# A change to a kernel

A Trainium2 kernel in raw Bass. Each change is traced through the code before it is run; then its result is given, and at the end why.

## The inputs

From the reference program:

~~~python
D_MODEL = 2048
BATCH = 1
SEQ = 256
DEPTH = 1
HEAD_DIM = 64
SWA_Q_HEADS = D_MODEL // (2 * HEAD_DIM)
SWA_KV_HEADS = max(1, SWA_Q_HEADS // 8)
SWA_GROUP = SWA_Q_HEADS // SWA_KV_HEADS
SWA_WINDOW = 128
SWA_BLOCK = 128
MOBA_HEADS = D_MODEL // (2 * HEAD_DIM)
MOBA_BLOCK = 256
MOBA_TOPK = 3
MOBA_Q_CHUNK = 32
N_HEADS = SWA_Q_HEADS + MOBA_HEADS
D_SWA = SWA_Q_HEADS * HEAD_DIM
D_SWA_KV = SWA_KV_HEADS * HEAD_DIM
D_MOBA = MOBA_HEADS * HEAD_DIM
D_MIX = D_SWA + D_MOBA
D_QKV = D_SWA + 2 * D_SWA_KV + 3 * D_MOBA
SPLIT_POINTS = [D_SWA, D_SWA + D_SWA_KV, D_SWA + 2 * D_SWA_KV,
                D_SWA + 2 * D_SWA_KV + D_MOBA, D_SWA + 2 * D_SWA_KV + 2 * D_MOBA]
REL_BUCKETS = 32
REL_MAX_DISTANCE = 2048
N_GROUPS = 4
EXPERTS_PER_GROUP = 8
N_EXPERTS = N_GROUPS * EXPERTS_PER_GROUP
D_EXPERT = 512
EXPERT_TOPK = 2
EPS = 1e-6
NEG = -1e30
SCALE = 1.0 / math.sqrt(HEAD_DIM)
kernel_name = 'hybrid_swa_sink_moba_hmoe_adaln'
_drawn_inputs = setup_inputs
def setup_inputs(seed: int = 0) -> dict:
    key = jax.random.key(seed)
    ks = jax.random.split(key, 20)
    def nrm(k, shape, scale):
        return jax.random.normal(k, shape, jnp.float32) * scale
    d = D_MODEL
    return {
        'x': nrm(ks[0], (BATCH, SEQ, d), 1.0),
        'c': nrm(ks[1], (BATCH, d), 1.0),
        'rel_bias': nrm(ks[2], (REL_BUCKETS, N_HEADS), 0.5),
        'w_ada': nrm(ks[3], (DEPTH, d, 6 * d), 0.5 * d ** -0.5),
        'b_ada': nrm(ks[4], (DEPTH, 6 * d), 0.1),
        'norm1_g': 1.0 + nrm(ks[5], (DEPTH, d), 0.02),
        'norm2_g': 1.0 + nrm(ks[6], (DEPTH, d), 0.02),
        'w_qkv': nrm(ks[7], (DEPTH, d, D_QKV), d ** -0.5),
        'attn_sinks': nrm(ks[8], (DEPTH, SWA_Q_HEADS), 0.5),
        'swa_out_g': 1.0 + nrm(ks[9], (DEPTH, D_SWA), 0.02),
        'moba_out_g': 1.0 + nrm(ks[10], (DEPTH, D_MOBA), 0.02),
        'w_o': nrm(ks[11], (DEPTH, D_MIX, d), D_MIX ** -0.5),
        'w_group': nrm(ks[12], (DEPTH, d, N_GROUPS), d ** -0.5),
        'b_group': nrm(ks[13], (DEPTH, N_GROUPS), 0.01),
        'w_expert_router': nrm(ks[14], (DEPTH, d, N_EXPERTS), d ** -0.5),
        'b_expert_router': nrm(ks[15], (DEPTH, N_EXPERTS), 0.01),
        'w_gate': nrm(ks[16], (DEPTH, N_EXPERTS, d, D_EXPERT), d ** -0.5),
        'w_up': nrm(ks[17], (DEPTH, N_EXPERTS, d, D_EXPERT), d ** -0.5),
        'w_down': nrm(ks[18], (DEPTH, N_EXPERTS, D_EXPERT, d), D_EXPERT ** -0.5),
        'final_g': 1.0 + nrm(ks[19], (d,), 0.02),
    }
def setup_inputs(seed=0):
    import zlib
    import numpy as np
    out = dict(_drawn_inputs(seed))
    spreads = {}
    factors = {'norm1_g': 6.597,
     'norm2_g': 4.979,
     'attn_sinks': 8.0,
     'swa_out_g': 8.0,
     'moba_out_g': 8.0,
     'b_group': 8.0,
     'b_expert_router': 27.238,
     'final_g': 8.372}
    for name, (base, spread) in spreads.items():
        noise = np.random.default_rng([zlib.crc32(name.encode()), seed]).standard_normal(out[name].shape)
        drawn = base * np.exp(spread * noise) if base else spread * noise
        out[name] = __import__('jax').numpy.asarray(drawn.astype(out[name].dtype))
    for name, factor in factors.items():
        out[name] = (out[name] * factor).astype(out[name].dtype)
    return out
~~~

## The kernel

This version passes the check below. Parts that the changes do not touch are left out, as marked.

~~~python
import math
from contextlib import ExitStack
import numpy as np
import concourse.bass as bass
from concourse import mybir
F32 = mybir.dt.float32
I32 = mybir.dt.int32
ALU = mybir.AluOpType
ACT = mybir.ActivationFunctionType
AX = mybir.AxisListType
P = 128
D = 2048
T = 256
H = T // P
KT = D // P
HD = 64
NHA, NHB = 16, 16
NH = NHA + NHB
KVA = 2
# ... lines 20 to 23 left out
E = G * EPG
# ... lines 25 to 31 left out
RING = 8
SLOT = 4096
CW = 256
FIRST = [0, 2, 6, 10, 14, 16]
# ... lines 36 to 38 left out
COLS = [0, (NHA + 2 * KVA) * HD, (NHA + 2 * KVA + NHB) * HD, (NHA + 2 * KVA + 2 * NHB) * HD]
PE0 = 16
HALF = D // 2
SH1, SC1, G1, SH2, SC2, G2 = range(6)
UL = 384
EXP_CHUNKS = 6
# ... lines 45 to 50 left out
    return np.where(n < exact, n, np.minimum(large, BUCKETS - 1))
GROUP = ([(0, k) for k in range(4)] + [(1, k) for k in range(4)] + [(0, 4), (0, 5)] + [(2, k) for k in range(4)]
         + [(1, 4), (1, 5)] + [(3, k) for k in range(4)] + [(2, 4), (2, 5), (3, 4), (3, 5)])
GU_AT = [GROUP.index((i, 0)) for i in range(4)]
# ... lines 55 to 61 stand in the diff
C_DG = C_IOTA + SLOTS
C_DE = C_DG + G
C_REV = C_DE + EPG
C_N = C_REV + P
# ... lines 66 to 99 left out
def stream_plan():
    order = []
    def add(kind, i, who, value):
        order.append((kind, i, sum(o[2] is not None for o in order) % RING, who, value))
# ... lines 104 to 115 left out
    def wo(g, half):
        if (g, half) == (0, 0):
            add("wo", (g, half), "pe", PE0)
# ... lines 119 to 187 left out
def layer_kernel(nc, x, c, rel_bias, w_ada, b_ada, norm1_g, norm2_g, w_qkv, attn_sinks, swa_out_g,
                 moba_out_g, w_o, w_group, b_group, w_router, b_router, w_gate, w_up, w_down,
                 final_g, cst_d, line_d, out):
    order, number, held, BEFORE, S0 = stream_plan()
# ... lines 192 to 198 left out
    down_v = w_down[0].rearrange("e (k p) n -> e p k n", p=P)
    u_scr = nc.dram_tensor("u_scr", [NH, UL], F32, kind="Internal").ap()
    m_scr = nc.dram_tensor("m_scr", [2 * KT, P], F32, kind="Internal").ap()
    with ExitStack() as ctx:
        def sb(name, n, dt=F32):
            return ctx.enter_context(nc.sbuf_tensor(name, [P, n], dt))
        def sem(name):
            return ctx.enter_context(nc.semaphore(name))
        ring = sb("ring", RING * SLOT)
        r12 = sb("r12", 2 * H * D + SLOTS)
        r1, r2 = r12[:, 0:H * D], r12[:, H * D:2 * H * D]
        r3 = sb("r3", H * D)
        W = sb("W", 7424)
# ... lines 212 to 215 left out
        idr = sb("idr", H * P)
# ... lines 217 to 219 left out
        PS = ctx.enter_context(nc.psum_tensor("PS", [P, 8, 512], F32))
        def slot(s):
            return ring[:, s * SLOT:(s + 1) * SLOT]
        def x_half(s, i):
            return slot(s)[:, i * D:(i + 1) * D].rearrange("p (h n) -> p h n", h=H)
# ... lines 225 to 242 left out
        acc_of = [W[:, 6400:6400 + HALF], W[:, 5376:5376 + HALF]]
        sums = [W[:, 4864:4864 + T], W[:, 1024:1024 + T]]
        rowsA = rowsB = idr[:, :]
# ... lines 246 to 259 left out
        yd = W[:, 0:D]
        EQ = W[:, 2048:2560].rearrange("p (h n) -> p h n", h=H)
        selg = W[:, 3584:4096].rearrange("p (h n) -> p h n", h=H)
# ... lines 263 to 268 stand in the diff
        iota_pairs = gysq[:, 0:PAIRS]
        brow = W[0:1, 0:D]
        selc = [W[:, T * h:T * (h + 1)] for h in range(H)]
        selr = [W[:, 4864:4864 + T], idr[:, :]]
# ... lines 273 to 283 left out
        at = [0]
        def small(n):
            at[0] += n
            assert at[0] <= 665
            return sm[:, at[0] - n:at[0]]
# ... lines 289 to 293 left out
        BA2 = sm[:, at[0] - 2 * KT:at[0]]
# ... lines 295 to 317 left out
        assert rt_at[0] <= 2688
        FG = (S0 + EXP_CHUNKS * E - RING) % RING
        fgb, sqr = slot(FG)[:, 0:D], r12[:, 0:512]
# ... lines 321 to 326 stand in the diff
        tx_ps, xT_ok, wo_half, wo_ps, x1T_ok, sqx_ok, sqs_ok = (
            sem(n) for n in ("tx_ps", "xT_ok", "wo_half", "wo_ps", "x1T_ok", "sqx_ok", "sqs_ok"))
        ss_ps, wrA_ok, bw_ok, bw_ps, ab2_ok, ab2_ps, abT_ok, ab_out, ab2_in = (
            sem(n) for n in ("ss_ps", "wrA_ok", "bw_ok", "bw_ps", "ab2_ok", "ab2_ps", "abT_ok", "ab_out", "ab2_in"))
        tk_ps, x1_ok, brow_in, bias_ok, fin_ps, fin_ok, ynA_ok, ynB_ok = (
            sem(n) for n in ("tk_ps", "x1_ok", "brow_in", "bias_ok", "fin_ps", "fin_ok", "ynA_ok", "ynB_ok"))
        u_ps, u_ok, u_out = sem("u_ps"), sem("u_ok"), sem("u_out")
        ss_ok, ms_ok, rt_ok, id_ok = sem("ss_ok"), sem("ms_ok"), sem("rt_ok"), sem("id_ok")
        tr_ps, tr_act = sem("tr_ps"), sem("tr_act")
        aff_act, aff_dve = sem("aff_act"), sem("aff_dve")
        silu_e, silu_c = sem("silu_e"), sem("silu_c")
        qkv_ok, kv_ps, kv_ok = sem("qkv_ok"), sem("kv_ps"), sem("kv_ok")
        s_ps, lg_ok, p_ok, ysq_ok = sem("s_ps"), sem("lg_ok"), sem("p_ok"), sem("ysq_ok")
        pn_ok, pt_ps, pt_ok, y_ps, y_ok, sq_ok, yss_ps = (sem("pn_ok"), sem("pt_ps"), sem("pt_ok"), sem("y_ps"),
                                                          sem("y_ok"), sem("sq_ok"), sem("yss_ps"))
        yms_ok, yrt_ok = sem("yms_ok"), sem("yrt_ok")
        rw_in, wr_pad = sem("rw_in"), sem("wr_pad")
        rl_ps, rl_ok, rt_ps, pos_ps, mem_ok, ge_in, ge_ok, e2_in, e2_ok = (
            sem("rl_ps"), sem("rl_ok"), sem("rt_ps"), sem("pos_ps"), sem("mem_ok"), sem("ge_in"),
            sem("ge_ok"), sem("e2_in"), sem("e2_ok"))
        routed = sem("routed")
        eq_ok, sel_ok = sem("eq_ok"), sem("sel_ok")
        ga_ps, hg_act, heads_ok, rest_ok = sem("ga_ps"), sem("hg_act"), sem("heads_ok"), sem("rest_ok")
        ex_ok, silu_st, hid_ok, hd_ps, hidT_ok = sem("ex_ok"), sem("silu_st"), sem("hid_ok"), sem("hd_ps"), sem("hidT_ok")
        st_ps, selT_ok, yd_ok, sc_ps, acc_ok = sem("st_ps"), sem("selT_ok"), sem("yd_ok"), sem("sc_ps"), sem("acc_ok")
        cnt_ps, cnt_ok, base_ps, base_ok, gat_ok, win_ok, pairs_in, pad_ok, shift_ok = (
            sem("cnt_ps"), sem("cnt_ok"), sem("base_ps"), sem("base_ok"), sem("gat_ok"), sem("win_ok"),
            sem("pairs_in"), sem("pad_ok"), sem("shift_ok"))
        fg_in = sem("fg_in")
        f_ms, f_rt, f_r, o_ok, o_out = (sem("f_ms"), sem("f_rt"),
                                                    sem("f_r"), sem("o_ok"), sem("o_out"))
        v_ch, a_ch = sem("v_ch"), sem("a_ch")
        def on_ring(eng, kind, i):
            s, _, value = number[kind, i]
            eng.wait_ge(landed[s], value)
            return slot(s)
# ... lines 363 to 387 left out
        def _(sp):
            sp.dma_start(cT, c[0].rearrange("(p t) -> p t", t=KT)).then_inc(c_in, 16)
            sp.dma_start(cst[:, :], cst_d[:, 0:C_N]).then_inc(cst_in, 16)
            def first_inputs():
                sp.dma_start(x0, x_v).then_inc(x_in, 16)
                sp.dma_start(vrow[0:KT, :], norm1_g[0].rearrange("(t p) -> t p", p=P)).then_inc(vrow_in, 16)
                for i, v in enumerate((swa_out_g, moba_out_g)):
                    sp.dma_start(vrow[KT + i * KT // 2:KT + (i + 1) * KT // 2, :],
                                 v[0].rearrange("(t p) -> t p", p=P)).then_inc(vrow_in, 16)
                sp.dma_start(vrow[2 * KT:7 * KT, :],
                             b_ada[0, 0:5 * D].rearrange("(t p) -> t p", p=P)).then_inc(vrow_in, 16)
                sp.dma_start(vrow[7 * KT:8 * KT, :], norm2_g[0].rearrange("(t p) -> t p", p=P)).then_inc(vrow_in, 16)
            def read_by(sp, who, value):
                sp.wait_ge({"pe": pe_chunk, "qkv": qb_ps, "rows": rows_ok, "bias": lg_ok, "x": tx_ps, "wo": wo_ps, "half": wo_half, "kv": kv_ps}[who], value)
            def load(s, turn, dst, src):
                if turn > 1:
                    read_by(sp, *held[s][turn - 2])
                sp.dma_start(dst, src).then_inc(landed[s], 16)
            def expert_chunk(e, k, s):
                if k < 4:
                    v = (gate_v, up_v)[k % 2]
# ... lines 409 to 425 stand in the diff
            def eight_heads(s, i):
                src = bass.AP(u_scr.tensor, u_scr.offset + i * 8 * UL, [[1, P], [UL, 8], [1, T]])
                dst = slot(s)[:, i % 2 * D:(i % 2 + 1) * D].rearrange("p (h k) -> p h k", h=8)
                sp.dma_start(dst, src).then_inc((landed[s], upper_in)[i % 2], 16)
            for kind, i, s, _, _ in order:
                if s is not None:
                    here, turn = slot(s), number[kind, i][1]
# ... lines 433 to 437 left out
                if kind == "rows" and i[0] < QU:
# ... lines 439 to 441 left out
                    for a in (SH1, SC1):
                        n0 = a * D + FIRST[u] * P
                        load(s, turn if a == SH1 else 1, rows4[:, :, a], ada_v[:, m * k:m * k + m, n0:n0 + n])
                elif kind == "rows":
                    u, k = i
                    pt_, half = HALVES[u - QU]
                    n0 = pt_ * D + half * HALF
                    load(s, turn, here.rearrange("p (t n) -> p t n", t=4), ada_v[:, 4 * k:4 * k + 4, n0:n0 + HALF])
                elif kind == "qkv":
# ... lines 451 to 453 left out
                    elif q == QN - 1:
                        n0 = COLS[k // 2] + 512 * (k % 2)
                        load(s, turn, here[:, 0:6 * 512].rearrange("p (t n) -> p t n", t=6), qkv_v[:, FIRST[q]:KT, n0:n0 + 512])
# ... lines 457 to 466 left out
                elif kind == "heads":
                    read_by(sp, *held[s][turn - 2])
                    sp.wait_ge(u_out, 16)
                    eight_heads(s, 0)
                    eight_heads(s, 1)
                elif kind == "late":
                    here = slot(number["qkv", (0, 1)][0]).rearrange("p (t n) -> p t n", t=2)
                    sp.dma_start(here[:, :, 1024:2048], qkv_v[:, 0:2, COLS[3]:COLS[3] + 1024]).then_inc(late_in, 16)
                elif (kind, i) == ("more", 0):
                    sp.wait_ge(lg_ok, 8)
                    eight_heads(number["heads", 0][0], 2)
                elif kind == "more":
                    s = number["heads", 0][0]
                    sp.wait_ge(lg_ok, 16)
                    eight_heads(s, 3)
                    for i in range(2):
                        sp.wait_ge(lg_ok, 8 * (i + 3))
                        sp.dma_start(x_half(s, i), x_v[:, :, i * HALF:(i + 1) * HALF]).then_inc((landed[s], upper_in)[i], 16)
# ... lines 485 to 488 left out
            for m in range(6, EXP_CHUNKS * E):
                expert_load(m)
            def final_gain():
                sp.dma_start(fgb, bass.AP(final_g.tensor, final_g.offset, [[0, P], [1, D]])).then_inc(fg_in, 16)
            sp.wait_ge(pe_chunk, PE0 + EXP_CHUNKS * E - RING + 1)
            final_gain()
            sp.wait_ge(routed, 1)
            n_over = sp.value_load(ovi[0:1, 0:1], min_val=0, max_val=1)
            with sp.If(n_over > 0):
                sp.wait_ge(fg_in, 16)
                with sp.Fori(1, ROUNDS) as r:
                    with sp.Fori(0, E // 4) as g:
                        for m in range(24):
                            sp.wait_ge(pe_chunk, PE0 + EXP_CHUNKS * E * r + 24 * g + m - RING + 1)
                            i, k = GROUP[m]
                            dst, src = expert_chunk(bass.ds(4 * g + i, 1), k, (S0 + m) % RING)
                            sp.dma_start(dst, src).then_inc(landed[(S0 + m) % RING], 16)
                sp.wait_ge(pe_chunk, PE0 + ROUNDS * EXP_CHUNKS * E)
                final_gain()
            for k in range(2 * H):
                h, n0 = k // 2, k % 2 * (D // 2)
                sp.wait_ge(o_ok, k + 1)
                sp.dma_start(out_v[:, h, n0:n0 + D // 2], acc[:, h, n0:n0 + D // 2]).then_inc(o_out, 16)
            sp.wait_ge(o_out, 16 * 2 * H)
        @block.gpsimd
        def _(pool):
# ... lines 515 to 549 left out
            pool.wait_ge(ab_out, 16)
            flat = m_scr.rearrange("(s t) p -> s (t p)", s=2)
            for i in range(2):
                pool.dma_start(BA2[:, KT * i:KT * (i + 1)], flat[i].rearrange("(p t) -> p t", t=KT)).then_inc(ab2_in, 16)
# ... lines 554 to 560 stand in the diff
            pool.wait_ge(pad_ok, 3)
            pool.wait_ge(base_ok, ROUNDS)
            pool.wait_ge(ga_ps, KT)
            pool.dma_start(brow, b_ada[0:1, G2 * D:(G2 + 1) * D]).then_inc(brow_in, 16)
# ... lines 565 to 568 left out
            with pool.Fori(1, E // 4) as g:
                windows(0, g)
            n_over = pool.value_load(ovi[0:1, 0:1], min_val=0, max_val=1)
            with pool.If(n_over > 0):
                with pool.Fori(1, ROUNDS) as r:
                    with pool.Fori(0, E // 4) as g:
                        windows(r, g)
        @block.scalar
        def _(act):
# ... lines 578 to 589 left out
            for i in range(KT // 2):
                act.wait_ge(tr_ps, i + 1)
                A.activation(hT[:, 2 * i:2 * i + 2, :], PS[:, i % 4, :].rearrange("p (k t) -> p k t", k=2),
                             ACT.Copy).then_inc(tr_act, 1)
# ... lines 594 to 601 left out
            for k in range(4):
                for b in range(4):
# ... lines 604 to 608 left out
                    if k < 2:
                        A.activation(query(k, b), backwards(ps), ACT.Copy, scale=-SCALE).then_inc(qkv_ok, 1)
                    elif k == 2:
                        act.wait_ge(pad_ok, 3)
                        A.activation(own_half(b, 0), half_rows(ps, 0), ACT.Copy)
                        A.activation(own_half(b, 1), half_rows(ps, 1), ACT.Copy).then_inc(qkv_ok, 1)
                    else:
                        A.activation(value(b), ps, ACT.Copy).then_inc(qkv_ok, 1)
# ... lines 617 to 622 left out
            for g in range(KVA):
                for r in range(2):
                    A.activation(kTa[64 * r:64 * r + 64, 2 * g + r, :], ps[64 * g:64 * g + 64, 0:T], ACT.Copy)
            A.activation(v_sb[:, :, 0:P], ps[:, T:2 * T].rearrange("p (h n) -> p h n", h=H), ACT.Copy).then_inc(kv_ok, 1)
# ... lines 627 to 636 left out
            def pt_evac(h):
# ... lines 638 to 640 left out
                A.activation(PT[:, h % 4, :], PS[:, 2 + h % 2, 0:384], ACT.Copy).then_inc(pt_ok, 1)
# ... lines 642 to 650 left out
            def x_evac(j):
                act.wait_ge(tx_ps, j + 1)
                A.activation(x1T[:, 2 * j:2 * j + 2, :], PS[:, (7, 1)[j % 2], :].rearrange("p (b t) -> p b t", b=2),
                             ACT.Copy).then_inc(xT_ok, 1)
# ... lines 655 to 680 left out
            A.activation(abT, PS[0:2 * KT, 5, 0:P], ACT.Copy).then_inc(abT_ok, 1)
            act.wait_ge(rl_ps, 1)
            A.activation(lgT, PS[:, 4, 0:T], ACT.Copy).then_inc(rl_ok, 1)
# ... lines 684 to 686 left out
            def tokens_evac(i):
                h, n0 = i // 4, i % 4 * 512
                act.wait_ge(tk_ps, i + 1)
                A.activation(x1[:, h, n0:n0 + 512], PS[:, i % 4, :], ACT.Copy).then_inc(x1_ok, 1)
# ... lines 691 to 697 left out
            A.activation(cntT, PS[0:E, 6, 0:P], ACT.Copy).then_inc(cnt_ok, 1)
# ... lines 699 to 706 left out
                             bias=B2[:, t:t + 1]).then_inc(hg_act, 1)
            act.wait_ge(fin_ps, 1)
            for b in range(4):
                A.activation(g2b[:, 512 * b:512 * b + 512], PS[:, 4 + b, :], ACT.Copy).then_inc(fin_ok, 1)
# ... lines 711 to 729 stand in the diff
                if rest:
                    for t in range(KT):
                        act.wait_ge(ga_ps, KT + t // 2 * 2 + 2)
                        A.activation(hTc[:, t, T:PAIRS], PS[:, 6 + t // 2 % 2, t % 2 * T:t % 2 * T + T], ACT.Identity,
                                     scale=A2[:, t:t + 1], bias=B2[:, t:t + 1]).then_inc(hg_act, 1)
                exp_gate(3)
# ... lines 736 to 743 stand in the diff
                with act.Fori(1, ROUNDS) as r:
                    with act.Fori(0, E // 4) as g:
                        expert_group(E // 4 * r + g)
                act.wait_ge(acc_ok, 4 * E * ROUNDS + 1)
            A.activation(dmy, dmy, ACT.Sqrt)
            def last_root(h):
                act.wait_ge(f_rt, h + 1)
                A.activation(rstd[:, h:h + 1], rstd[:, h:h + 1], ACT.Sqrt).then_inc(f_r, 1)
            for k, (h, ch) in enumerate(TAIL):
                act.wait_ge(acc_ok, 8 * (E // 2 - 1) + k + 2)
# ... lines 754 to 760 stand in the diff
            V = nc.vector
            link, mark = chain(dve, v_ch)
            def mean_sq(dst, src, n):
                link(V.tensor_scalar(dst, src, 1.0 / n, EPS, ALU.mult, ALU.add))
# ... lines 765 to 799 left out
            def columns(j):
                pt_, half = HALVES[j]
                n = SUM_NO[half_part(j)]
                dst = {G1: g1c, SC2: A2n, SH2: B2n}[pt_][:, 8 * half:8 * half + 8]
# ... lines 804 to 807 left out
                link(V.tensor_tensor(dst, wide[:, ::32], dst, ALU.add))
                if pt_ == SC2:
                    link(V.tensor_tensor(dst, dst, g2n[:, 8 * half:8 * half + 8], ALU.mult))
# ... lines 811 to 830 left out
            V.tensor_scalar(rstd, ssum, 1.0 / D, EPS, ALU.mult, ALU.add).then_inc(ms_ok, 1)
            dve.wait_ge(rt_ok, 1)
            link(V.reciprocal(rstd, rstd))
            for h in range(H):
                V.tensor_scalar(idr[:, h * P:(h + 1) * P], ident, rstd[:, h:h + 1], None, ALU.mult).then_inc(id_ok, 1)
# ... lines 836 to 954 left out
            for h in range(H):
                V.tensor_scalar(rstd[:, h:h + 1], PS[:, 3 + 4 * h, 0:1], 1.0 / D, EPS, ALU.mult, ALU.add).then_inc(ms_ok, 1)
# ... lines 957 to 1039 left out
            def choose(dst, n0, h, ok):
                pairs = iota_pairs[:, n0:n0 + T]
                link(V.tensor_scalar(dst, pairs, R_d1[:, h:h + 1], None, ALU.is_equal))
                link(V.scalar_tensor_tensor(dst, pairs, R_d2[:, h:h + 1], dst, ALU.is_equal, ALU.max))
                V.tensor_scalar(dst, dst, rstd[:, h:h + 1], None, ALU.mult).then_inc(ok, 1)
# ... lines 1045 to 1072 left out
            def acc_add(p):
                for k in range(2 * 4):
                    h, ch = k // 4, k % 4
                    dve.wait_ge(sc_ps, 8 * p + k + 1)
                    a = acc[:, h, 512 * ch:512 * ch + 512]
                    V.tensor_tensor(a, a, PS[:, 6 + k % 2, :], ALU.add).then_inc(acc_ok, 1)
            def silu_up(g, i):
                dve.wait_ge(ex_ok, 4 * g + i + 1)
                V.tensor_scalar_add(ex, ex, 1.0).then_inc(silu_st, 1)
                dve.wait_ge(silu_st, 12 * g + 3 * i + 1)
                V.reciprocal(ex, ex).then_inc(silu_st, 1)
                dve.wait_ge(silu_st, 12 * g + 3 * i + 2)
                V.tensor_tensor(ex, ex, PS[:, i % 2, 0:T], ALU.mult).then_inc(silu_st, 1)
                dve.wait_ge(silu_st, 12 * g + 3 * i + 3)
# ... lines 1087 to 1094 stand in the diff
                for q in range(2):
# ... lines 1096 to 1107 stand in the diff
                a = acc[:, h, 512 * ch:512 * ch + 512]
                V.tensor_tensor(a, a, PS[:, TAIL_BANK[k % 4], :], ALU.add).then_inc(acc_ok, 1)
            for _ in range(8):
                row()
# ... lines 1112 to 1114 left out
            V.tensor_tensor(g2b[0:1, :], g2b[0:1, :], brow, ALU.add).then_inc(bias_ok, 1)
            build_sel(0, 0)
            dve.wait_ge(fin_ok, 4)
            def expert_group(g, q, n, tail=False):
# ... lines 1119 to 1134 stand in the diff
                    result(q, 3)
                    acc_add(2 * q + 1)
            with dve.Fori(0, E // 4 - 1) as g:
                expert_group(g, g, g)
            n_over = dve.value_load(ovi[0:1, 0:1], min_val=0, max_val=1)
            expert_group(E // 4 - 1, E // 4 - 1, E // 4 - 1, tail=True)
            with dve.If(n_over > 0):
                with dve.Fori(1, ROUNDS) as r:
                    V.tensor_scalar(posx, posx, -float(SLOTS), None, ALU.add).then_inc(shift_ok, 1)
                    dve.wait_ge(shift_ok, r)
                    build_sel(0, (E // 4 + 1) * r)
                    with dve.Fori(0, E // 4) as g:
                        expert_group(g, E // 4 * r + g, (E // 4 + 1) * r + g)
# ... lines 1148 to 1154 stand in the diff
                n0 = HALF * i
                a = acc[:, h, n0:n0 + HALF]
                V.scalar_tensor_tensor(a, a, rstd[:, h:h + 1], fgb[:, n0:n0 + HALF], ALU.mult, ALU.mult).then_inc(o_ok, 1)
            last_mean(0)
# ... lines 1159 to 1168 left out
        def _(pe):
            mm = nc.tensor.matmul
            pe.wait_ge(line_in, 32)
            mm(PS[0:NH, 7, 0:UL], relb, line[:, 0:UL], start=True, stop=True).then_inc(u_ps, 1)
            def transposes():
                for i in range(KT // 2):
                    if i >= 4:
                        pe.wait_ge(tr_act, i - 3)
                    for r in range(2):
                        t = 2 * i + r
                        for h in range(H):
                            last = mm(PS[:, i % 4, r * T + h * P:r * T + (h + 1) * P],
                                      x0[:, h, t * P:(t + 1) * P], idr[:, h * P:(h + 1) * P], start=True, stop=True)
                    last.then_inc(tr_ps, 1)
            def keep_warm(bank, n):
                for _ in range(n):
                    mm(PS[:, bank, 0:T], ident, cst[:, 0:T], start=True, stop=True)
            pe.wait_ge(vrow_in, 80)
            pe.wait_ge(cst_in, 16)
            mm(PS[:, 5, 0:8 * KT], vrow, ident, start=True, stop=True).then_inc(vec_ps, 1)
            keep_warm(6, 5)
# ... lines 1190 to 1192 left out
            def column_sums(u):
# ... lines 1194 to 1198 left out
                for r in range(4):
                    last = mm(PS[32 * r:32 * r + 32, bank, 0:32 * m].rearrange("p (t i) -> p t i", t=m), ones[:, 0:32], by_row[:, r],
# ... lines 1201 to 1203 left out
            keep_warm(6, 4)
            pe.wait_ge(tr_act, KT // 2)
            def keys_values():
                w = on_ring(pe, "qkv", (QN, 0)).rearrange("p (t n) -> p t n", t=KT)
                for t in range(KT):
                    mm(PS[:, 6, 0:T], w[:, t, 0:P], hT[:, t, :], start=(t == 0), stop=(t == KT - 1))
                for h in range(H):
                    for t in range(KT):
                        last = mm(PS[:, 6, T + h * P:T + (h + 1) * P], hT[:, t, h * P:(h + 1) * P], w[:, t, P:2 * P],
                                  start=(t == 0), stop=(t == KT - 1))
                last.then_inc(kv_ps, 1)
            def scores(h):
# ... lines 1216 to 1222 left out
                mm(PS[:, h % 2, 0:T], qT[:, h // 2, P:T], k, start=True, stop=True)
                mm(PS[:, h % 2, T:384], qT[:, h // 2, 0:P], k[:, 0:P], start=True, stop=True).then_inc(s_ps, 1)
            def weights(q, k, b):
# ... lines 1226 to 1228 left out
                if q:
                    w, n0 = on_ring(pe, "qkv", (q, k)).rearrange("p (t n) -> p t n", t=4), 0
                else:
                    w, n0 = on_ring(pe, "qkv", (0, k // 2)).rearrange("p (t n) -> p t n", t=2), k % 2 * 1024
                return w, n0 + (256 * b if k < 3 else b // 2 * 512)
            for q in range(QN):
# ... lines 1235 to 1237 left out
                for k in range(4):
# ... lines 1239 to 1248 left out
                    for b in range(4):
# ... lines 1250 to 1261 left out
                        w, n0 = weights(q, k, b)
# ... lines 1263 to 1283 left out
            def values(b):
# ... lines 1285 to 1287 left out
                for (q0, pk, half, st, sp_) in ((P, 0, 0, True, False), (P, 1, 1, False, True), (0, 2, 0, True, True)):
                    for r in range(2):
                        h = 2 * b + r
                        n0 = (h // (NHA // KVA)) * HD if h < NHA else KVA * HD + (h - NHA) * HD
# ... lines 1292 to 1310 left out
            def square_sum(i):
                pe.wait_ge(sq_ok, KT // 2 * i + 1)
                pe.wait_ge(ysq_ok, (KT // 2 - 1) * (i + 1))
                mm(PS[:, 6, i * T:(i + 1) * T], ones, ysq[:, i * T:(i + 1) * T], start=True, stop=True).then_inc(yss_ps, 1)
# ... lines 1315 to 1328 left out
            for half in range(2):
                w = on_ring(pe, "wo", (0, half)).rearrange("p (t n) -> p t n", t=KT // 2)
                for b in range(4):
# ... lines 1332 to 1338 left out
                    elif b == 3:
                        last.then_inc(pe_chunk, PE0)
# ... lines 1341 to 1346 left out
            for g in range(1, 4):
                column_sums(half_part(2 + g))
                for half in range(2):
# ... lines 1350 to 1353 left out
                    for b in range(4):
                        if (g, half, b) == (3, 1, 3):
                            pe.wait_ge(bw_ok, 1)
                            mm(PS[:, 6, 0:NR], ones, bw, start=True, stop=True).then_inc(bw_ps, 1)
# ... lines 1358 to 1392 left out
            for h in range(H):
                last = mm(PS[:, 5, h * NR:(h + 1) * NR], lgT[:, h * P:(h + 1) * P], pick, start=True, stop=True)
# ... lines 1395 to 1399 left out
            keep_warm(4, 3)
            pe.wait_ge(mem_ok, 1)
            mm(PS[0:E, 6, 0:P], R_mem[:, 0], ones, start=True, stop=False)
            mm(PS[0:E, 6, 0:P], R_mem[:, 1], ones, start=False, stop=True).then_inc(cnt_ps, 1)
            mm(PS[:, 7, 0:E], tri, R_mem[:, 0], start=True, stop=True)
            mm(PS[:, 7, E:3 * E], ones, R_mem[:, 0].unsqueeze(1).to_broadcast([P, H, E]), start=True, stop=False)
            mm(PS[:, 7, E:2 * E], tri, R_mem[:, 1], start=False, stop=False)
            mm(PS[:, 7, 2 * E:3 * E], ones, R_mem[:, 1], start=False, stop=True).then_inc(pos_ps, 1)
            pe.wait_ge(cnt_ok, 1)
            pe.wait_ge(heads_ok, 5)
            mm(PS[:, 5, 0:2 * E], cntT, heads[:, 0:2 * E], start=True, stop=False)
            pe.wait_ge(cnt_ok, 2)
            mm(PS[:, 5, 0:2 * E], moreT, heads[:, 2 * E:4 * E], start=False, stop=True).then_inc(base_ps, 1)
# ... lines 1413 to 1415 left out
            def gather(t, h):
                return mm(PS[:, t % 4, 0:T], x1[:, h, t::KT], selc[h], start=(h == 0), stop=(h == H - 1))
            keep_warm(4, 3)
# ... lines 1419 to 1428 left out
            def gather_rest():
                pe.wait_ge(rest_ok, H)
                for t in range(KT):
                    if t >= 4 and t % 2 == 0:
                        pe.wait_ge(hg_act, KT + t - 2)
                    for h in range(H):
                        last = mm(PS[:, 6 + t // 2 % 2, t % 2 * T:t % 2 * T + T], x1[:, h, t::KT], selr[h],
                                  start=(h == 0), stop=(h == H - 1))
                    last.then_inc(ga_ps, 1)
            def chunk_at(g, m):
                s = (S0 + m) % RING
                pe.wait_ge(landed[s], BEFORE[s] + 16 * (1 + m // RING) + 48 * g)
                return s
            def scatter(p, more):
                pe.wait_ge(selT_ok, p + 1)
                pe.wait_ge(yd_ok, 4 * p + 4 + more)
                for k in range(8):
                    h, ch = k // 4, k % 4
                    pe.wait_ge(acc_ok, 8 * p + max(1, k))
                    mm(PS[:, 6 + k % 2, :], selT[:, h * P:(h + 1) * P], yd[:, 512 * ch:512 * ch + 512],
                       start=True, stop=True).then_inc(sc_ps, 1)
            def sel_transpose(p, pi):
                for h in range(H):
                    last = nc.tensor.transpose(PS[:, 2, h * P:(h + 1) * P], selg[:, h, pi * P:(pi + 1) * P], ident)
                last.then_inc(st_ps, 1)
            def first_gate_up():
                pe.wait_ge(hg_act, KT - 3)
                for half in range(2):
                    s = chunk_at(0, GU_AT[0] + 2 * half)
                    chunk_at(0, GU_AT[0] + 2 * half + 1)
                    w = ring[:, s * SLOT:(s + 2) * SLOT].rearrange("p (m t n) -> p m t n", m=2, n=FE)
                    for t in range(KT // 2):
# ... lines 1461 to 1463 left out
                            pe.wait_ge(win_ok, 1)
                        for j in range(2):
                            last = mm(PS[64 * j:64 * j + 64, 0, :].rearrange("p (m n) -> p m n", m=2),
# ... lines 1467 to 1477 stand in the diff
                        for j in range(2):
                            last = mm(PS[64 * j:64 * j + 64, i % 2, :].rearrange("p (m n) -> p m n", m=2),
                                      hE[i % 2][:, k], w[:, :, t, 256 * j:256 * j + 256],
                                      start=(k == 0), stop=(k == KT - 1))
                    last.then_inc(pe_chunk, 2)
                    if half == 0 and between:
                        between()
# ... lines 1485 to 1502 stand in the diff
                        pe.wait_ge(acc_ok, 8 * p + k)
                    mm(PS[:, TAIL_BANK[k % 4], :], selT[:, h * P:(h + 1) * P], yd[:, 512 * ch:512 * ch + 512],
                       start=True, stop=True).then_inc(sc_ps, 1)
            def expert_group(g, n, rest=False, tail=False, more=0, follow=True):
                def hid_transpose(i):
                    pe.wait_ge(hid_ok, 4 * g + i + 1)
# ... lines 1509 to 1515 stand in the diff
                        pe.wait_ge(selT_ok, 2 * g + 2)
                    if i == 0:
                        pe.wait_ge(fin_ok, 4)
# ... lines 1519 to 1525 stand in the diff
                                    ch = 2 * i2 + q
# ... lines 1527 to 1537 stand in the diff
                hid_transpose(2)
                if rest:
                    gather_rest()
                def first_scatter():
# ... lines 1542 to 1562 stand in the diff
                last = mm(PS[:, 4 + b, :], ones, g2b[:, 512 * b:512 * b + 512], start=True, stop=True)
            last.then_inc(fin_ps, 1)
            expert_group(0, 0, rest=True)
            with pe.Fori(1, E // 4 - 1) as g:
                expert_group(g, g)
            expert_group(E // 4 - 1, E // 4 - 1, tail=True)
            pe.wait_ge(routed, 1)
            n_over = pe.value_load(ovi[0:1, 0:1], min_val=0, max_val=1)
            with pe.If(n_over > 0):
                with pe.Fori(1, ROUNDS) as r:
                    gate_up(E // 4 * r, 0)
                    with pe.Fori(0, E // 4 - 1) as g:
                        expert_group(E // 4 * r + g, (E // 4 + 1) * r + g, more=2)
                    expert_group(E // 4 * r + E // 4 - 1, (E // 4 + 1) * r + E // 4 - 1, more=2, follow=False)
# ... lines 1577 to 1597 left out
~~~

## The check

Each version is built for the chip and then run in the instruction-level simulator with its race detector on. The run must end, and the outputs must be finite and agree with the reference within bounds. A version can fail by a data race, a semaphore race, a deadlock, NaN or inf, wrong values, a read of memory that it has not written, or a refusal by the build. The simulator fills memory that was never written with NaN and refuses most reads of bytes that still belong to an earlier tile.

## Change 1, to the kernel above

~~~diff
--- before.py
+++ after.py
@@ -55,7 +55,11 @@
 DN_AT = [GROUP.index((i, 4)) for i in range(4)]
 GU_END = [k + 4 for k in GU_AT]
 DN_END = [k + 2 for k in DN_AT]
-TAIL = [(0, 0), (0, 1), (1, 0), (1, 1), (0, 2), (0, 3), (1, 2), (1, 3)]
+LAST_GROUP = ([(0, k) for k in range(4)] + [(1, k) for k in range(4)] + [(0, 4), (0, 5), (1, 4), (1, 5)]
+              + [(2, k) for k in range(4)] + [(3, k) for k in range(4)] + [(2, 4), (2, 5), (3, 4), (3, 5)])
+LAST_GU_AT = [LAST_GROUP.index((i, 0)) for i in range(4)]
+LAST_DN_AT = [LAST_GROUP.index((i, 4)) for i in range(4)]
+TAIL = [(h, ch) for h in range(2) for ch in range(4)]
 TAIL_BANK = [6, 7, 4, 5]
 C_ID, C_TRI, C_ONE = 0, P, 2 * P
 C_IOTA = 3 * P
@@ -263,6 +267,7 @@
         selT = W[:, 4096:4352]
         ex, hid = [W[:, 4352 + T * i:4352 + T * (i + 1)] for i in range(2)]
         hidT = W[:, 5120:5376].rearrange("p (b n) -> p b n", b=2)
+        hidT_last = idr[:, :].rearrange("p (b n) -> p b n", b=2)
         g2b = W[:, 5376:5376 + D]
         junk = W[:, 0:D]
         hE = [v.rearrange("p (k n) -> p k n", n=SLOTS) for v in (gysq[:, :], W[:, 2560:3584])]
@@ -321,6 +326,7 @@
         x_in, cst_in, small_in, line_in = sem("x_in"), sem("cst_in"), sem("small_in"), sem("line_in")
         c_in, vrow_in, vec_ps, qb_ps = (sem(n) for n in ("c_in", "vrow_in", "vec_ps", "qb_ps"))
         landed = [sem(f"landed{s}") for s in range(RING)]
+        piece_in, piece_ps = sem("piece_in"), sem("piece_ps")
         upper_in, late_in = sem("upper_in"), sem("late_in")
         pe_chunk = sem("pe_chunk")
         ab_ok, rows_ok, sum_ps, sum_ok = sem("ab_ok"), sem("rows_ok"), sem("sum_ps"), sem("sum_ok")
@@ -409,17 +415,20 @@
                     t0 = (k // 2) * (KT // 2)
                     return (slot(s).rearrange("p (t n) -> p t n", n=FE), v[e, :, t0:t0 + KT // 2, :])
                 return (slot(s).rearrange("p (t n) -> p t n", n=D), down_v[e, :, 2 * (k - 4):2 * (k - 4) + 2, :])
-            def last_down(j, s):
-                return (slot(s).rearrange("p (t n) -> p t n", n=HALF), down_v[E - 1, :, :, HALF * j:HALF * (j + 1)])
+            def last_down(ch, s):
+                n0 = D * (ch % 2)
+                return (slot(s)[:, n0:n0 + D].rearrange("p (t n) -> p t n", n=512), down_v[E - 1, :, :, 512 * ch:512 * ch + 512])
             def expert_load(m):
                 if m < RING:
                     read_by(sp, *held[(S0 + m) % RING][-1])
                 else:
                     sp.wait_ge(pe_chunk, PE0 + m - RING + 1)
-                i, k = GROUP[m % 24]
+                i, k = (GROUP if m < EXP_CHUNKS * E - 24 else LAST_GROUP)[m % 24]
                 e = 4 * (m // 24) + i
                 if e == E - 1 and k >= 4:
-                    dst, src = last_down(k - 4, (S0 + m) % RING)
+                    dst, src = last_down(2 * (k - 4), (S0 + m) % RING)
+                    sp.dma_start(dst, src).then_inc(piece_in, 16)
+                    dst, src = last_down(2 * (k - 4) + 1, (S0 + m) % RING)
                 else:
                     dst, src = expert_chunk(e, k, (S0 + m) % RING)
                 sp.dma_start(dst, src).then_inc(landed[(S0 + m) % RING], 16)
@@ -554,7 +563,7 @@
             def windows(r, g):
                 for i in range(4):
                     first = pool.value_load(base_i[0:1, bass.ds(E * r + 4 * g + i, 1)], min_val=0, max_val=PAIRS)
-                    free = GU_END[i - 2] if i > 1 else GU_END[i + 2] - 24
+                    free = GU_END[i - 2] if i > 1 else max(GU_END[i + 2], LAST_GU_AT[i + 2] + 4) - 24
                     pool.wait_ge(pe_chunk, PE0 + EXP_CHUNKS * E * r + 24 * g + free)
                     span = bass.AP(hTc.tensor, hTc.offset + first, [list(hTc.ap[0]), [PAIRS, KT], [1, SLOTS]])
                     nc.gpsimd.tensor_copy(hE[i % 2], span).then_inc(win_ok, 1)
@@ -711,19 +720,28 @@
             def selT_evac(p):
                 act.wait_ge(st_ps, p + 1)
                 A.activation(selT, PS[:, 2, 0:T], ACT.Copy).then_inc(selT_ok, 1)
-            def expert_group(q, rest=False):
+            def expert_group(q, rest=False, tail=False):
                 def exp_gate(i):
-                    act.wait_ge(pe_chunk, PE0 + 24 * q + GU_END[i])
+                    act.wait_ge(pe_chunk, PE0 + 24 * q + (LAST_GU_AT[i] + 4 if tail else GU_END[i]))
                     if i:
                         act.wait_ge(hid_ok, 4 * q + i)
                     A.activation(ex, PS[:, i % 2, 0:T], ACT.Exp, scale=-1.0).then_inc(ex_ok, 1)
                 def hidT_evac(i):
                     act.wait_ge(hd_ps, 4 * q + i + 1)
-                    A.activation(hidT, PS[:, 3, 0:T].rearrange("p (b n) -> p b n", b=2), ACT.Copy).then_inc(hidT_ok, 1)
+                    A.activation(hidT_last if tail and i == 3 else hidT, PS[:, 3, 0:T].rearrange("p (b n) -> p b n", b=2),
+                                 ACT.Copy).then_inc(hidT_ok, 1)
                 exp_gate(0)
                 selT_evac(2 * q)
                 exp_gate(1)
                 hidT_evac(0)
+                if tail:
+                    hidT_evac(1)
+                    exp_gate(2)
+                    selT_evac(2 * q + 1)
+                    hidT_evac(2)
+                    exp_gate(3)
+                    hidT_evac(3)
+                    return
                 exp_gate(2)
                 hidT_evac(1)
                 hidT_evac(2)
@@ -736,8 +754,9 @@
                 selT_evac(2 * q + 1)
                 hidT_evac(3)
             expert_group(0, rest=True)
-            with act.Fori(1, E // 4) as g:
+            with act.Fori(1, E // 4 - 1) as g:
                 expert_group(g)
+            expert_group(E // 4 - 1, tail=True)
             act.wait_ge(routed, 1)
             n_over = act.value_load(ovi[0:1, 0:1], min_val=0, max_val=1)
             with act.If(n_over > 0):
@@ -754,7 +773,8 @@
                 A.activation(sqr, acc[:, h, 512 * ch:512 * ch + 512], ACT.Square,
                              accum_out=part[:, h, ch:ch + 1]).then_inc(f_ms, 1)
                 act.wait_ge(f_ms, k + 1)
-            last_root(0)
+                if k == 6:
+                    last_root(0)
             last_root(1)
         @block.vector
         def _(dve):
@@ -1087,8 +1107,8 @@
                 if i:
                     dve.wait_ge(hd_ps, 4 * g + i)
                 V.tensor_tensor(hid, ex, PS[:, i % 2, T:2 * T], ALU.mult).then_inc(hid_ok, 1)
-            def result(g, i):
-                dve.wait_ge(pe_chunk, PE0 + 24 * g + DN_END[i])
+            def result(g, i, tail=False):
+                dve.wait_ge(pe_chunk, PE0 + 24 * g + (LAST_DN_AT[i] + 2 if tail else DN_END[i]))
                 bank = 2 if i == 3 else 4
                 ydv = yd.rearrange("p (i q n) -> p i q n", i=2, q=2)
                 g2v = g2b.rearrange("p (i q n) -> p i q n", i=2, q=2)
@@ -1096,12 +1116,14 @@
                     rows = slice(64 * q, 64 * q + 64)
                     V.tensor_tensor(ydv[64 * (i % 2):64 * (i % 2) + 64, :, q, :], PS[rows, bank:bank + 2, :],
                                     g2v[rows, :, q, :], ALU.mult).then_inc(yd_ok, 1)
-            def last_result(j):
-                dve.wait_ge(pe_chunk, PE0 + EXP_CHUNKS * E - 1 + j)
-                for q in range(2):
-                    n0 = HALF * j + 512 * q
-                    V.tensor_tensor(yd[64:128, n0:n0 + 512], PS[64 * q:64 * q + 64, j, :],
-                                    g2b[64 * q:64 * q + 64, n0:n0 + 512], ALU.mult).then_inc(yd_ok, 1)
+            def last_result(ch):
+                if ch % 2 == 0:
+                    dve.wait_ge(piece_ps, ch // 2 + 1)
+                else:
+                    dve.wait_ge(pe_chunk, PE0 + EXP_CHUNKS * E - 1 + ch // 2)
+                n0 = 512 * ch
+                V.tensor_tensor(yd[64:128, n0:n0 + 512], PS[64:128, ch, :], g2b[64:128, n0:n0 + 512],
+                                ALU.mult).then_inc(yd_ok, 1)
             def last_add(k):
                 h, ch = TAIL[k]
                 dve.wait_ge(sc_ps, 8 * (E // 2 - 1) + k + 1)
@@ -1119,16 +1141,19 @@
                 silu_up(q, 0)
                 silu_up(q, 1)
                 result(q, 0)
-                silu_up(q, 2)
-                result(q, 1)
+                if not tail:
+                    silu_up(q, 2)
+                result(q, 1, tail)
                 acc_add(2 * q)
+                if tail:
+                    silu_up(q, 2)
                 silu_up(q, 3)
                 result(q, 2)
                 dve.wait_ge(st_ps, 2 * q + 2)
                 build_sel(g + 1, n + 1)
                 if tail:
-                    last_result(0)
-                    last_result(1)
+                    for ch in range(4):
+                        last_result(ch)
                     for k in range(8):
                         last_add(k)
                 else:
@@ -1148,7 +1173,7 @@
                 dve.wait_ge(fg_in, 32)
             dve.wait_ge(fg_in, 16)
             def last_mean(h):
-                dve.wait_ge(f_ms, (6, 8)[h])
+                dve.wait_ge(f_ms, 4 * h + 4)
                 link(V.reduce_sum(ssum[:, h:h + 1], part[:, h, 0:4], axis=AX.X))
                 V.tensor_scalar(rstd[:, h:h + 1], ssum[:, h:h + 1], 1.0 / D, EPS, ALU.mult, ALU.add).then_inc(f_rt, 1)
             def last_half(h, i):
@@ -1467,11 +1492,12 @@
                                       hTc[:, k, 0:SLOTS], w[:, :, t, 256 * j:256 * j + 256],
                                       start=(k == 0), stop=(k == KT - 1))
                     last.then_inc(pe_chunk, 2)
-            def gate_up(g, i, between=None):
+            def gate_up(g, i, between=None, tail=False):
+                at = (LAST_GU_AT if tail else GU_AT)[i]
                 pe.wait_ge(win_ok, 4 * g + i + 1)
                 for half in range(2):
-                    s = chunk_at(g, GU_AT[i] + 2 * half)
-                    chunk_at(g, GU_AT[i] + 2 * half + 1)
+                    s = chunk_at(g, at + 2 * half)
+                    chunk_at(g, at + 2 * half + 1)
                     w = ring[:, s * SLOT:(s + 2) * SLOT].rearrange("p (m t n) -> p m t n", m=2, n=FE)
                     for t in range(KT // 2):
                         k = half * (KT // 2) + t
@@ -1485,18 +1511,22 @@
             def last_expert():
                 g = E // 4 - 1
                 pe.wait_ge(hidT_ok, 4 * g + 4)
-                for j in range(2):
-                    w = slot(chunk_at(g, DN_AT[3] + j)).rearrange("p (b n) -> p b n", b=4)
-                    for b in range(4):
-                        for q in range(2):
-                            last = mm(PS[64 * q:64 * q + 64, j, :], hidT[:, b % 2, 64 * (b // 2):64 * (b // 2) + 64],
-                                      w[:, b, 512 * q:512 * q + 512], start=(b == 0), stop=(b == 3))
-                    last.then_inc(pe_chunk, 1)
                 p = 2 * g + 1
                 pe.wait_ge(selT_ok, p + 1)
+                for ch in range(4):
+                    if ch % 2 == 0:
+                        s = (S0 + LAST_DN_AT[3] + ch // 2) % RING
+                        pe.wait_ge(piece_in, 8 * ch + 16)
+                    else:
+                        s = chunk_at(g, LAST_DN_AT[3] + ch // 2)
+                    w = slot(s)[:, D * (ch % 2):D * (ch % 2) + D].rearrange("p (b n) -> p b n", b=4)
+                    for b in range(4):
+                        last = mm(PS[64:128, ch, :], hidT_last[:, b % 2, 64 * (b // 2):64 * (b // 2) + 64], w[:, b],
+                                  start=(b == 0), stop=(b == 3))
+                    last.then_inc((piece_ps, pe_chunk)[ch % 2], 1)
                 for k, (h, ch) in enumerate(TAIL):
-                    if k % 4 == 0:
-                        pe.wait_ge(yd_ok, 4 * p + 4 + k // 2)
+                    if k < 4:
+                        pe.wait_ge(yd_ok, 4 * p + 3 + k)
                     if k >= 4:
                         pe.wait_ge(acc_ok, 8 * p + k - 2)
                     elif k < 2:
@@ -1509,7 +1539,7 @@
                     for b in range(2):
                         last = nc.tensor.transpose(PS[:, 3, b * P:(b + 1) * P], hid[:, b * P:(b + 1) * P], ident)
                     last.then_inc(hd_ps, 1)
-                def down(i):
+                def down(i, between=None):
                     pe.wait_ge(hidT_ok, 4 * g + i + 1)
                     bank = 2 if i == 3 else 4
                     if i == 3:
@@ -1519,7 +1549,7 @@
                     if i == 1:
                         pe.wait_ge(yd_ok, 8 * g + 2 + more)
                     for j in range(2):
-                        w = slot(chunk_at(g, DN_AT[i] + j)).rearrange("p (b n) -> p b n", b=2)
+                        w = slot(chunk_at(g, (LAST_DN_AT if tail else DN_AT)[i] + j)).rearrange("p (b n) -> p b n", b=2)
                         for b in range(2):
                             for i2 in range(2):
                                 for q in range(2):
@@ -1527,11 +1557,26 @@
                                     last = mm(PS[64 * q:64 * q + 64, bank + i2, :], hidT[:, b, 64 * j:64 * j + 64],
                                               w[:, b, 512 * ch:512 * ch + 512], start=(j + b == 0), stop=(j + b == 2))
                         last.then_inc(pe_chunk, 1)
+                        if j == 0 and between:
+                            between()
                 pe.wait_ge(sel_ok, 2 * n + 2)
                 sel_transpose(2 * g, 0)
                 gate_up(g, 1)
                 hid_transpose(0)
                 down(0)
+                if tail:
+                    hid_transpose(1)
+                    down(1)
+                    scatter(2 * g, more)
+                    gate_up(g, 2, tail=True)
+                    sel_transpose(2 * g + 1, 1)
+                    def third_transpose():
+                        hid_transpose(2)
+                        keep_warm(4, 6)
+                    gate_up(g, 3, third_transpose, tail=True)
+                    down(2, lambda: hid_transpose(3))
+                    last_expert()
+                    return
                 gate_up(g, 2)
                 hid_transpose(1)
                 down(1)
@@ -1542,21 +1587,14 @@
                     if rest:
                         pe.wait_ge(hg_act, 2 * KT)
                     scatter(2 * g, more)
-                if tail:
-                    first_scatter()
-                    gate_up(g, 3)
-                else:
-                    gate_up(g, 3, first_scatter)
+                gate_up(g, 3, first_scatter)
                 sel_transpose(2 * g + 1, 1)
                 down(2)
                 hid_transpose(3)
-                if tail:
-                    last_expert()
-                else:
-                    down(3)
-                    if follow:
-                        gate_up(g + 1, 0)
-                    scatter(2 * g + 1, more)
+                down(3)
+                if follow:
+                    gate_up(g + 1, 0)
+                scatter(2 * g + 1, more)
             first_gate_up()
             pe.wait_ge(bias_ok, 1)
             for b in range(4):
~~~

### Trace

1. Hunks in order.
- `LAST_GROUP`, `LAST_GU_AT`, `LAST_DN_AT`, and `TAIL` in row-major order.
- `hidT_last`, a view of `idr`.
- New semaphores `piece_in`, `piece_ps`.
- `last_down` now loads 512-column pieces, two per slot. `expert_load` uses `LAST_GROUP` for the last 24 chunks and sends the first piece of each pair to `piece_in`.
- `windows`: later `free` for i = 0, 1.
- Scalar: `expert_group(tail)`, with group 7 outside the loop; `last_root(0)` moves to k == 6.
- Vector: `result(tail)`, `last_result(ch)` on banks 0..3, reordered tail, `last_mean` waits.
- Tensor: `gate_up(tail)`, `last_expert` by column piece, `down(between)`, and a tail sequence of its own.

2. Chunk numbers. `GU_AT` = [0,4,10,16] and `DN_AT` = [8,14,20,22]; `LAST_GU_AT` = [0,4,12,16] and `LAST_DN_AT` = [8,10,20,22]. The tail consumes gate_up(1) to 8, down(0) to 10, down(1) to 12, gate_up(2) to 16, gate_up(3) to 20, down(2) to 22, then two. That matches the load order. `exp_gate` waits 4, 8, 16, 20; `result` waits 10, 12, 22. All are reached.

3. Pool. `free` becomes 16-24 = -8 for i = 0 and stays 20-24 = -4 for i = 1. Window 0 of group g waits for count 16 of group g-1, reached before PE needs that window. After round 0's last group, count 16 is also the end of its gate_up(2), the last reader of `hE[0]`. Closed.

4. Does the tail deadlock? PE: hid_transpose(0), down(0), hid_transpose(1), down(1), scatter, gate_up(2), sel_transpose, gate_up(3) with hid_transpose(2) inside. The last needs `hid_ok` 4g+3, from `silu_up(q, 2)`. That follows `acc_add(2 * q)`, fed by the already issued scatter, and `exp_gate(2)`, at count 16, already reached. ACT then runs `hidT_evac(2)` before `exp_gate(3)`; its `hd_ps` comes from the middle of gate_up(3), before count 20. `hid_transpose(3)` inside down(2) needs `silu_up(q, 3)`, which precedes `result(q, 2)` on DVE. No cycle.

5. Could `hidT` be overwritten during down(2)? `hidT_evac(3)` runs between j = 0 and j = 1, but writes `hidT_last`. Its bytes are `idr`, last shown read as `selr[1]` in group 0's gather_rest, earlier in PE order than the transpose that raises `hd_ps`. Evacuations 1 and 2 follow transposes issued after down(0) and down(1), which read `hidT` first. Closed.

6. PSUM. `keep_warm(4, 6)` writes bank 4 after scatter waited `yd_ok` 8g+4, which is result(1)'s last read; down(2) restarts the bank with start. hid_transpose(3) uses bank 3, outside the accumulation in banks 4 and 5. `last_expert` writes banks 0..3: `hidT_ok` 4g+4 covers banks 0, 1 (through `hid_ok`) and bank 3, while `selT_ok` p+1 covers bank 2. sel_transpose into bank 2 follows scatter's `selT_ok` 2g+1. Closed.

7. Tail counts. `yd_ok` is 8g+6 after result(2), then 8g+7..8g+10. PE waits 4p+3+k = 8g+7+k with p = 2g+1. Row h = 0 consumes ch = k, and h = 1 finds all four ready. For k ≥ 4, `acc_ok` 8p+k-2 means add k-4 is done, given the initial one. Banks 4 and 5 at k = 2, 3 follow result(2) by the same `yd_ok`. The operands `PS[64:128]`, `yd[64:128]` and `g2b[64:128]` share partitions. Each `w[:, b]` is 512 wide, one bank. Closed.

8. Final norm. With row-major `TAIL`, `f_ms` 4 completes h = 0 and 8 completes h = 1. `last_root(0)` at k == 6 waits for DVE, whose last_adds do not need that root. No cycle.

9. Loads of the last down pieces. For k = 4:
~~~python
dst, src = last_down(2 * (k - 4), (S0 + m) % RING)
sp.dma_start(dst, src).then_inc(piece_in, 16)
~~~
m = 190 sends piece 0 to `piece_in` and piece 1 to `landed`; m = 191 sends piece 2 to `piece_in` and piece 3 to `landed`. PE waits `pe.wait_ge(piece_in, 8 * ch + 16)`: 16 for ch = 0 and 32 for ch = 2. The totals fit. Is the wait for 16 attributable to piece 0 alone?

10. The gates on SP are `PE0 + m - RING + 1`: 183 for m = 190 and 184 for m = 191, relative to PE0. Group 7 starts at 168, so these are group counts 15 and 16. gate_up raises the count by 2 per half, 14 then 16, so one increment releases both gates. SP then issues all four pieces back to back. Nothing makes the DMA of piece 2 wait for piece 0 to land or for PE's wait on 16.

11. PE arrives at that wait only after gate_up(3), down(2) and `hidT_ok`, so both DMAs may have been in flight for some time. The Trainium skill's DMA page says a DMA's 16 increments come from up to 16 engines that finish independently, that completion is not FIFO per issuing engine, and that two in-flight DMAs sharing one semaphore let a wait pass before the first has landed; it asks for one semaphore per in-flight slot. With ten increments from piece 0 and six from piece 2, `piece_in` is 16 while piece 0 is partly missing.

12. Does another wait cover it? PE waits on `landed` of piece 1's slot only after ch = 0's matmuls, and that count is raised by a different DMA. No earlier wait covers piece 0. The printed output and first-input semaphores are different: `o_out` and `vrow_in` (80 for five loads) are waited at their totals, and the head loads alternate `landed` and `upper_in`. The wait for 32 is a total and sound; the wait for 16 is not.

13. Old readers of the two slots: chunks 182 and 183 are gate/up of expert 2, finished at count 16. The second piece of a slot carries no gate of its own but follows the same SP wait. `final_gain` at 185 still targets the slot of chunk 184, read by gate_up(3)'s first half and free at 186. Closed.

14. Ranking: ordering, banks and values elsewhere hold. The fault is `piece_in` reaching 16 by increments of either of two unordered DMAs. It is structural on every run, since both are released by one `pe_chunk` step, even if timing usually lands piece 0 first. The forecast is a report of a semaphore race on `piece_in`. What remains open is whether the detector treats DMAs of one SP queue as ordered; in that case the version would pass.

Verdict before the run: it fails with a semaphore race (chance of passing: 30 in 100).

### Result

The version failed with a semaphore race.

~~~text
SemaphoreRace: PE (I-6562) waits for semaphore $116 piece_in >= 16, which can be met by SP (I-613) (incremented it to 16) and also by SP (I-616) (incremented it to 32): on hardware the wait may pass after either.
~~~

## Trying a fix

Steps 9 to 12 found this fault: the message's PE wait `piece_in >= 16` is the one at `ch = 0`, and SP's increments to 16 and 32 come from pieces 0 and 2. Each first piece needs its own semaphore, which leaves both loads free to overlap.

~~~diff
--- before.py
+++ after.py
@@ -327,5 +327,5 @@
         c_in, vrow_in, vec_ps, qb_ps = (sem(n) for n in ("c_in", "vrow_in", "vec_ps", "qb_ps"))
         landed = [sem(f"landed{s}") for s in range(RING)]
-        piece_in, piece_ps = sem("piece_in"), sem("piece_ps")
+        piece_in, piece_ps = [sem(f"piece_in{j}") for j in range(2)], sem("piece_ps")
         upper_in, late_in = sem("upper_in"), sem("late_in")
         pe_chunk = sem("pe_chunk")
@@ -428,5 +428,5 @@
                 if e == E - 1 and k >= 4:
                     dst, src = last_down(2 * (k - 4), (S0 + m) % RING)
-                    sp.dma_start(dst, src).then_inc(piece_in, 16)
+                    sp.dma_start(dst, src).then_inc(piece_in[k - 4], 16)
                     dst, src = last_down(2 * (k - 4) + 1, (S0 + m) % RING)
                 else:
@@ -1517,5 +1517,5 @@
                     if ch % 2 == 0:
                         s = (S0 + LAST_DN_AT[3] + ch // 2) % RING
-                        pe.wait_ge(piece_in, 8 * ch + 16)
+                        pe.wait_ge(piece_in[ch // 2], 16)
                     else:
                         s = chunk_at(g, LAST_DN_AT[3] + ch // 2)
~~~

Chunk `k = 4` raises `piece_in[0]` and `k = 5` raises `piece_in[1]`, each once by 16, and PE waits for that whole total at `ch = 0` and `ch = 2`, so no other DMA can meet either wait. The `landed` counts stay at one increment per chunk. One more semaphore is needed, likely within those available. The remaining risk is a second fault in the reordered tail that the first stop hid; its printed counts and bank reuse agree. Chance of passing: 85 in 100.

The patched version passed the check.

The run confirms that `piece_in[0]` and `piece_in[1]`, each raised by one load, remove the race and that no further fault stops the check; the patched version was not run on a chip. The patch cures the fault and gives up neither the overlap of the loads nor any of the tail's new order, at the cost of one semaphore. The build accepted the count of semaphores. The printed lines show no other place to mend.

## Why change 1 failed

The rule, from the message and the Trainium skill's DMA page: with two loads in flight on one semaphore, only the wait for their total is sound. Before the change each piece of `last_down` filled its own slot and raised that slot's `landed[s]`, so the two loads never shared a count.

A chip could be harmed too: PE could read `w` before piece 0 has landed. How often this kernel would hit it is not run.

The trace in hindsight. Steps 10 and 11 decided it, and step 12 correctly found no other wait covering piece 0.

One line of step 1 is false: it says that `free` in `windows` is later for i = 0 and i = 1, but for i = 1 it stays 20 - 24 = -4, as step 3 says. This did not bear on the verdict.

The first result settles the doubt of step 14: the increments of these two loads, issued from one SP queue, are not treated as ordered on `piece_in`. Step 5 rested on the last printed read of `idr`, since parts of the kernel are left out. The patched version keeps `hidT_last` and the tail order that steps 2 to 8 closed, and its pass agrees with them in the simulator only.

To carry over. When a change puts two loads on one semaphore with rising waits, check whether the second is ordered after the first wait, or after the first load has landed. If it is ordered after neither, only the wait for the total is sound; an earlier wait needs such an order or a semaphore of its own for each load.
